# A change to a kernel

A Trainium2 kernel in raw Bass. Each change is traced through the code before it is run; then its result is given, and at the end why.

## The inputs

From the reference program:

~~~python
D_MODEL = 2048
BATCH = 1
SEQ = 256
DEPTH = 1
DIFF_HEADS = 8
DIFF_D = 64
NSA_HEADS = 8
NSA_KV = 2
NSA_GROUP = NSA_HEADS // NSA_KV
NSA_DK = 128
NSA_DV = 128
CMP_LEN = 32
CMP_STRIDE = 16
CMP_HIDDEN = 256
SLC_LEN = 64
SLC_TOPK = 16
WINDOW = 512
N_BUCKETS = 32
MAX_DISTANCE = 128
D_FF = 5632
CONV_W = 3
Q_BLOCK = 128
EPS = 1e-6
NEG = -1e30
FORCE = 1e30
TINY = 1e-30
DIFF_QK = DIFF_HEADS * 2 * DIFF_D
DIFF_V = DIFF_HEADS * 2 * DIFF_D
NSA_Q = NSA_HEADS * NSA_DK
NSA_K = NSA_KV * NSA_DK
NSA_V = NSA_KV * NSA_DV
N_GATES = NSA_HEADS * 3
SPLIT_SIZES = (DIFF_QK, DIFF_QK, DIFF_V, NSA_Q, NSA_K, NSA_V, NSA_K, NSA_V, NSA_K, NSA_V, N_GATES)
IN_COLS = 2 * DIFF_QK + DIFF_V + NSA_Q + 3 * (NSA_K + NSA_V) + N_GATES
MIX_WIDTH = DIFF_HEADS * 2 * DIFF_D + NSA_HEADS * NSA_DV
ATTN_WIDTH = D_MODEL // 2
HEAD_DIM = 64
N_Q_HEADS = ATTN_WIDTH // HEAD_DIM
N_KV_HEADS = 2
GROUP = N_Q_HEADS // N_KV_HEADS
KV_WIDTH = N_KV_HEADS * HEAD_DIM
WINDOW_2 = 128
BLOCK = 128
def setup_inputs(seed=0):
    out = dict(first_inputs(seed))
    for name, value in second_inputs(seed + 1).items():
        if name != "x":
            out[name + "_2"] = value
    return out
def setup_inputs(seed=0):
    import zlib
    import numpy as np
    out = dict(_drawn_inputs(seed))
    spreads = {}
    factors = {'lambda_q2': 8.0,
     'cmp_pos_k': 8.0,
     'conv_b': 5.884,
     'rnn_lb_logits_2': 8.0,
     'rnn_norm_gain_2': 3.908}
    for name, (base, spread) in spreads.items():
        noise = np.random.default_rng([zlib.crc32(name.encode()), seed]).standard_normal(out[name].shape)
        drawn = base * np.exp(spread * noise) if base else spread * noise
        out[name] = __import__('jax').numpy.asarray(drawn.astype(out[name].dtype))
    for name, factor in factors.items():
        out[name] = (out[name] * factor).astype(out[name].dtype)
    return out
~~~

## The kernel

This version passes the check below. Parts that the changes do not touch are left out, as marked.

~~~python
import math
import numpy as np
import concourse.bass as bass
from concourse import mybir
from contextlib import ExitStack
F32 = mybir.dt.float32
F32R = mybir.dt.float32r
ALU = mybir.AluOpType
ACT = mybir.ActivationFunctionType
AX = mybir.AxisListType
P = 128
D = 2048
S = 256
TT = S // P
# ... lines 15 to 17 left out
TINY = 1e-30
HD = 8
HN = 8
NKV = 2
GATES = HN * 3
NB_BUCKETS = 32
CMP_LEN, CMP_STRIDE, HID = 32, 16, 256
NC = (S - CMP_LEN) // CMP_STRIDE + 1
LAM_INIT = 0.8 - 0.6 * math.exp(0.0)
C_DQ, C_DK, C_DV, C_NQ = 0, 1024, 2048, 3072
C_KC, C_VC, C_KS, C_VS, C_KW, C_VW, C_G = 4096, 4352, 4608, 4864, 5120, 5376, 5632
# ... lines 29 to 32 left out
C_QA, C_KA, C_VA, C_QR, C_FR, C_IR, C_GR = 0, 1024, 1152, 1280, 2304, 3328, 4352
IN2 = 5376
SK = 384
LEVELS = (64, 32, 16, 8, 4, 2, 1)
STAGES = 8
SPLITS = 4
TILE = 1024
NW = 512
TC = TILE // NW
FW = 256
FC = TILE // FW
FT = 2 * KC // FC
class Gemm:
    def __init__(self, kind, first, blocks, tiles, acc=0):
        self.kind, self.first, self.blocks, self.tiles, self.acc = kind, first, blocks, tiles, acc
# ... lines 48 to 53 left out
    for name, kind, blocks, tiles in order:
# ... lines 55 to 93 left out
    for n, ln in enumerate(LEVELS):
# ... lines 95 to 106 left out
def build(nc, w, out, scratch):
    G = plan()
    ctx = ExitStack()
    sems = {}
    def ev(name):
        if name not in sems:
            sems[name] = ctx.enter_context(nc.semaphore(name))
        return sems[name]
    with ctx:
        def sb(name, shape, dt=F32, on=ctx):
            return on.enter_context(nc.sbuf_tensor(name, shape, dt))
        stage = sb("stage", [P, STAGES, TILE])
# ... lines 119 to 121 left out
        ident = sb("ident", [P, P])
# ... lines 123 to 135 left out
        QT = sb("QT", [P, 32, S], F32, mixer1)
        proj = sb("proj", [P, TT, IN1], F32, mixer1)
        bias = sb("bias", [P, 16, SK], F32, mixer1)
        work = sb("work", [P, 3072], F32, mixer1)
        gates = sb("gates", [P, TT, GATES], F32, mixer1)
        mixer1.close()
        scores = work[:, 0:4 * SK].rearrange("p (a m k) -> p a m k", a=2, m=2)
        probs = work[:, 4 * SK:6 * SK].rearrange("p (a k) -> p a k", a=2)
        probsT = work[:, 6 * SK:8 * SK].rearrange("p (a k) -> p a k", a=2)
# ... lines 145 to 149 left out
        hot = work[0:NB_BUCKETS, 1024:1024 + SK]
        flip = work[:, 1536:1664]
        urow = work[0:16, 2048:2048 + SK]
        blocks = grow[:, 0:2 * CMP_LEN * NKV * NC].rearrange("p (v l g c) -> p v l g c", v=2, l=CMP_LEN, g=NKV)
        w2 = proj[:, 0, C_KC:C_KC + 512].rearrange("p (v a n) -> p v a n", v=2, a=2)
        hid = proj[:, 1, C_KC:C_KC + 4 * 2 * NC].rearrange("p (v a c) -> p v a c", v=2, a=2)
        kcT = proj[:, 1, C_KC + 128:C_KC + 128 + 2 * NC]
        vc = proj[0:NC, 1, C_KC + 192:C_KC + 192 + NKV * P].rearrange("p (g d) -> p g d", g=NKV)
# ... lines 158 to 164 stand in the diff
        far = sb("far", [P, SK], F32, mixer2)
        scores2 = sb("scores2", [P, 2, SK], F32, mixer2)
        probsT2 = sb("probsT2", [P, 2, SK], F32, mixer2)
        sinks = sb("sinks", [P, 2, HA], F32, mixer2)
        sums = sb("sums", [P, 9, P], F32, mixer2)
# ... lines 170 to 195 left out
        PS = ctx.enter_context(nc.psum_tensor("PS", [P, 8, 512], F32))
        ln = {"dve": 0, "act": 0, "pool": 0}
        def then(eng, name, ins):
            ln[name] += 1
            ins.then_inc(ev("self_" + name), 1)
            eng.wait_ge(ev("self_" + name), ln[name])
        GAIN = {"n1": 0, "n2": 16, "n3": 32, "n4": 48, "attn": 64, "subln": 72, "rnn": 73, "one": 74}
        C_LB = 76
        def gain_of(turn, c):
            if turn == "mix1":
                at = GAIN["subln"] if c < HD else GAIN["one"]
            elif turn == "mix2":
                at = GAIN["attn"] + c if c < 8 else GAIN["rnn"]
            else:
                at = GAIN[turn] + c
            return cols[:, at:at + 1]
        def src_of(turn, t, c):
            if turn == "mix1":
                at = C_DQ + c * P if c < HD else C_NQ + (c - HD) * P
                return proj[:, t, at:at + P]
            if turn == "mix2":
                at = C_QA + c * P if c < 8 else C_IR + (c - 8) * P
# ... lines 218 to 229 left out
        def used(n):
            return n + SPLITS
# ... lines 232 to 261 left out
        def _(sp):
            def tile_in(slot, n, src, dst):
                sp.wait_ge(ev("lo_done"), n + 1)
                sp.dma_start(dst, src).then_inc(ev(f"landed{slot}"), 16)
# ... lines 266 to 281 left out
            def feat(name):
                m, c0, other, step = UP[name]
                with sp.Fori(0, G[name].blocks) as i:
                    for j in range(FT):
                        q, kh = j // (FT // 2), j % (FT // 2)
                        src = m[kh * FC * P:(kh + 1) * FC * P, bass.ds(i * step + (c0 + q * other), FW)]
# ... lines 288 to 290 left out
            for j in range(G["cmp"].tiles):
                m = (w["cmp_k_w1"], w["cmp_v_w1"])[j // 8][0]
                r = (j % 8) * FC * P
                tile_in(j % STAGES, G["cmp"].first + j, m[r:r + FC * P, :].rearrange("(c p) n -> p c n", p=P),
                        stage[:, j % STAGES, :].rearrange("p (c n) -> p c n", c=FC))
# ... lines 296 to 311 left out
        def _(pool):
# ... lines 313 to 315 left out
            pool.dma_start(ident[:, :], w["ident"]).then_inc(ev("ident_in"), 16)
# ... lines 317 to 322 left out
            pool.dma_start(vecs[0:CMP_LEN, 1, :], w["cmp_pos_k"][0]).then_inc(ev("vecs_in"), 16)
            pool.dma_start(vecs[CMP_LEN:2 * CMP_LEN, 1, :], w["cmp_pos_v"][0]).then_inc(ev("vecs_in"), 16)
# ... lines 325 to 327 left out
            for j, nm in enumerate(("lambda_q1", "lambda_q2", "lambda_k1", "lambda_k2")):
                pool.dma_start(lamv[:, j, :], w[nm][0:1, :].broadcast_to((P, 64))).then_inc(ev("lam_in"), 16)
# ... lines 330 to 332 left out
            pool.wait_ge(ev("scratch_out"), 16)
            pool.dma_start(hankel, bass.AP(scratch.tensor, 0, [[1, P], [SK, 16], [1, S]])).then_inc(ev("hankel_in"), 16)
            pool.wait_ge(ev("half_set"), 1)
            def inv_sqrt(n, dst, src, k):
# ... lines 337 to 348 stand in the diff
                    for a in range(2):
# ... lines 350 to 356 stand in the diff
            inv_sqrt(4, small[:, 4:6], small[:, 2:4], 2)
            pool.wait_ge(ev("g_lo"), 1 + 22)
            pool.dma_start(grow[:, :], w["post_ffn_norm"][0:1, :].broadcast_to((P, D))).then_inc(ev("grow_in"), 16)
            inv_sqrt(5, small[:, 4:6], small[:, 2:4], 2)
            pool.wait_ge(ev("resid"), 4)
            pool.dma_start(grow[:, :], w["mix_post_gain_2"][0:1, :].broadcast_to((P, D))).then_inc(ev("grow_in"), 16)
            pool.dma_start(far[:, :], w["far"]).then_inc(ev("mix2_in"), 16)
            pool.dma_start(sinks[:, 0, :], w["attn_sinks_2"][0:1, :].broadcast_to((P, HA))).then_inc(ev("mix2_in"), 16)
# ... lines 365 to 368 left out
            for n in range(HR * TT):
# ... lines 370 to 372 left out
                if t == 0:
                    if h >= 1:
                        pool.wait_ge(ev("cross_mm"), h)
                    pool.tensor_tensor(kcross[:, :], fac[:, 7, :], key, ALU.mult).then_inc(ev("kcross_done"), 1)
                if n >= 1:
                    pool.wait_ge(ev("att_mm"), n)
                many = key.rearrange("p (o t) -> p o t", o=1).broadcast_to((P, 7, P))
                pool.tensor_tensor(kf[:, 0:7, :], fac[:, 0:7, :], many, ALU.mult).then_inc(ev("kf"), 1)
            inv_sqrt(7, small[:, 4:6], small[:, 2:4], 2)
            inv_sqrt(8, hstat[:, 2, :], hstat[:, 1, :], 16)
            inv_sqrt(9, small[:, 4:6], small[:, 2:4], 2)
            inv_sqrt(10, small[:, 4:6], small[:, 2:4], 2)
            pool.wait_ge(ev("g_lo"), 1 + 22 + 16)
# ... lines 386 to 391 stand in the diff
            squares = [PS[:, 4 * t:4 * t + 4, :].rearrange("p b n -> p (b n)") for t in range(TT)]
            def tok(name, dst):
                g = G[name]
                def tile(i, b, j, n):
                    s = b * g.tiles + j
                    wd = TC * (width(name, b) if i is None else NW)
                    act.wait_ge(ev("tile_used"), used(n - SPLITS + 1))
                    act.wait_ge(ev(f"landed{s % STAGES}"), turn_at(name, i, s))
                    nc.scalar.activation(whi[:, s % SPLITS, 0:wd], stage[:, s % STAGES, 0:wd], ACT.Copy)\
                        .then_inc(ev("hi_done"), 1)
                def take(i, b):
                    col, nb, bank, wd = place(name, i, b)
                    act.wait_ge(ev("tile_used"), used((nb + 1) * g.tiles + g.first))
# ... lines 405 to 409 left out
                if dst is not None:
                    act.wait_ge(ev("acc_free"), 2 + g.acc + g.blocks)
# ... lines 412 to 420 left out
            def feat(name, conv):
                g = G[name]
                gT = gT1 if conv else gT2
                def tiles(i, js):
                    for j in js:
                        act.wait_ge(ev("tile_used"), used(i * FT + (g.first + j - SPLITS + 1)))
                        act.wait_ge(ev(f"landed{j}"), i * 16 + (g.first // STAGES + 1) * 16)
                        nc.scalar.activation(whi[:, j % SPLITS, :], stage[:, j, :], ACT.Copy).then_inc(ev("hi_done"), 1)
                def low_sums(i, s):
                    act.wait_ge(ev("tile_used"), used(i * FT + (g.first + FT)))
                    nc.scalar.activation(lowsum, PS[:, 4 * s:4 * s + 4, S:2 * S], ACT.Copy).then_inc(ev("low_out"), 1)
# ... lines 432 to 440 left out
                def high_parts(i):
                    if conv:
                        act.wait_ge(ev("conv_done"), i + (g.acc + 1))
                        nc.scalar.activation(lowsum[:, 0:2, :], post[:, 0:2, :], ACT.Gelu_apprx_tanh).then_inc(ev("gelu"), 1)
# ... lines 445 to 447 left out
                    nc.scalar.activation(gT[:, span(i * k, k), 0:S], post[:, 0:k, :], ACT.Copy).then_inc(ev("g_hi"), 1)
# ... lines 449 to 464 left out
                if conv:
                    first_tap(g.blocks - 1)
                high_parts(g.blocks - 1)
            act.sem_inc(ev("begun"), 1)
            act.wait_ge(ev("x_in"), 16)
            sum_squares(x, yacc)
            split_turned("n1")
            act.wait_ge(ev("lam_dot"), 1)
# ... lines 473 to 496 stand in the diff
                        for q, (lo, hi) in enumerate(((0, P), (P, SK))):
                            last = nc.scalar.activation(scores[:, s % 2, m, lo:hi], scores[:, s % 2, m, lo:hi], ACT.Exp,
                                                        bias=stat[:, s % 2, 2 * m + q:2 * m + q + 1],
                                                        accum_out=stat[:, s % 2, 4 + 2 * m + q:5 + 2 * m + q])
                    last.then_inc(ev("exp1"), 1)
                if s >= 2:
# ... lines 503 to 509 stand in the diff
                last = nc.scalar.activation(work[:, n * P:(n + 1) * P], proj[:, t, C_DQ + h * P:C_DQ + (h + 1) * P], ACT.Square,
                                            accum_out=hstat[:, 0, n:n + 1])
            last.then_inc(ev("hssq"), 1)
            split_turned("mix1")
# ... lines 514 to 522 left out
            act.wait_ge(ev("acc_free"), 2 + G["down1b"].acc + 4)
# ... lines 524 to 540 left out
            for n in range(4):
                act.wait_ge(ev("logf_mm"), n + 1)
                nc.scalar.activation(logf[:, n // 2, 4 * (n % 2):4 * (n % 2) + 4, :].rearrange("p a b -> p (a b)"),
                                     PS[:, n, :], ACT.Copy).then_inc(ev("logf_out"), 1)
            for s in range(HA + 2):
# ... lines 546 to 552 left out
                if s >= 2:
# ... lines 554 to 556 left out
                    nc.scalar.activation(probsT2[:, s % 2, :], PS[:, 2 + s % 2, 0:SK], ACT.Copy).then_inc(ev("pt_out2"), 1)
            def cross_out(h):
# ... lines 559 to 561 left out
                nc.scalar.activation(crossT[:, :], PS[:, 4, 0:P], ACT.Copy).then_inc(ev("cross_out"), 1)
# ... lines 563 to 569 left out
            for n in range(NR + 2):
                if n < NR:
# ... lines 572 to 575 left out
                    nc.scalar.activation(fac.rearrange("p a b -> p (a b)"), PS[:, 0:2, :].rearrange("p a b -> p (a b)"),
                                         ACT.Exp).then_inc(ev("fac"), 1)
# ... lines 578 to 600 left out
        def _(dve):
# ... lines 602 to 611 left out
                    dve.wait_ge(ev("tile_used"), used((nb + 1) * g.tiles + g.first))
# ... lines 613 to 617 left out
            def feat(name, conv):
                g = G[name]
                gT = gT1 if conv else gT2
                def tiles(i, js):
# ... lines 622 to 650 left out
                def low_parts(i):
                    k = 2 if conv else 4
                    dve.wait_ge(ev("g_hi"), i + (g.acc + 1))
                    nc.vector.tensor_tensor(gT[:, span(i * k, k), S:2 * S], post[:, 0:k, :],
                                            gT[:, span(i * k, k), 0:S].bitcast(F32), ALU.subtract).then_inc(ev("g_lo"), 1)
# ... lines 656 to 676 left out
            def mean_square(k, src, dst, count, ready, n):
                dve.wait_ge(ev(ready), n)
                nc.vector.tensor_scalar(dst, src, 1.0 / count, EPS, ALU.mult, ALU.add).then_inc(ev("var"), 1)
# ... lines 680 to 685 left out
            def split_turned(turn):
                for c in range(KC):
                    dve.wait_ge(ev("acthi_" + turn), c // 2 * 2 + 2)
                    nc.vector.scalar_tensor_tensor(actT[:, c, S:2 * S], PS[:, c // 2, (c % 2) * S:(c % 2 + 1) * S],
                                                   gain_of(turn, c), actT[:, c, 0:S].bitcast(F32),
                                                   ALU.mult, ALU.subtract).then_inc(ev("actlo_" + turn), 1)
            def residual(k, n, gain):
# ... lines 693 to 695 left out
                for t in range(TT):
                    then(dve, "dve", nc.vector.scalar_tensor_tensor(yacc[:, t, :], yacc[:, t, :], small[:, 4 + t:5 + t],
                                                                    grow[:, :], ALU.mult, ALU.mult))
                    nc.vector.tensor_tensor(x[:, t, :], x[:, t, :], yacc[:, t, :], ALU.add).then_inc(ev("resid"), 1)
            def me(ins):
                then(dve, "dve", ins)
            dve.sem_inc(ev("lo_done"), STAGES)
            dve.sem_inc(ev("acc_free"), 2)
            dve.sem_inc(ev("pre_done"), 2)
            dve.sem_inc(ev("g_lo"), 1)
            dve.wait_ge(ev("urow_mm"), 1)
            nc.vector.memset(urow[:, S:SK], NEG).then_inc(ev("urow"), 1)
            nc.vector.tensor_copy(urow[:, 0:S], PS[0:16, 5, 0:S]).then_inc(ev("urow"), 1)
# ... lines 709 to 720 left out
            nc.vector.tensor_reduce(small[:, 8:10], lamv[:, 0:2, :], AX.X, ALU.add).then_inc(ev("lam_dot"), 1)
# ... lines 722 to 728 left out
            for t in range(TT):
                nc.vector.tensor_scalar(yacc[:, t, :], x[:, t, :], small[:, 4 + t:5 + t], None, ALU.mult)\
                    .then_inc(ev("normed"), 1)
            split_turned("n1")
            dve.wait_ge(ev("early_exp"), 1)
            me(nc.vector.tensor_tensor(small[:, 12:13], small[:, 11:12], small[:, 10:11], ALU.subtract))
            me(nc.vector.tensor_scalar(small[:, 12:13], small[:, 12:13], LAM_INIT, None, ALU.subtract))
            me(nc.vector.tensor_tensor(lbs[:, 32:40], lbs[:, 16:24], lbs[:, 24:32], ALU.add))
            me(nc.vector.reciprocal(lbs[:, 32:40], lbs[:, 32:40]))
# ... lines 738 to 788 stand in the diff
                    dve.wait_ge(ev("pt_mm1"), s - 1)
                head = s if s < HD else HD + (s - HD) // 2
                maps = 2 if s < HD else 1
                b = bias[:, head:head + 1, :].broadcast_to((P, maps, SK))
                me(nc.vector.tensor_tensor(scores[:, s % 2, 0:maps, :], PS[:, 2 * (s % 2):2 * (s % 2) + maps, 0:SK], b, ALU.add))
                nm = stat[:, s % 2, 0:4].rearrange("p (m q) -> p m q", q=2)
                nc.vector.tensor_reduce(nm[:, 0:maps, 0], scores[:, s % 2, 0:maps, 0:P], AX.X, ALU.max, negate=True)
                nc.vector.tensor_reduce(nm[:, 0:maps, 1], scores[:, s % 2, 0:maps, P:SK], AX.X, ALU.max, negate=True)\
                    .then_inc(ev("max1"), 1)
            def weigh(s):
# ... lines 799 to 802 left out
                if s < HD:
# ... lines 804 to 810 left out
                    for q, (lo, hi) in enumerate(((0, P), (P, SK))):
                        last = nc.vector.scalar_tensor_tensor(probs[:, s % 2, lo:hi], scores[:, s % 2, 1, lo:hi],
                                                              st[:, 10 + q:11 + q], probs[:, s % 2, lo:hi],
                                                              ALU.mult, ALU.add)
                    last.then_inc(ev("probs1"), 1)
                else:
                    r = s - HD
                    g = gates[:, :, :].rearrange("p t (h b) -> p h t b", b=3)[:, r // 2, :, 1 + r % 2]
# ... lines 819 to 842 stand in the diff
            for t in range(TT):
                o = proj[:, t, C_DQ:C_DQ + HD * P].rearrange("p (h d) -> p h d", h=HD)
                nc.vector.tensor_tensor(o, o, r[:, :, t, :].broadcast_to((P, HD, P)), ALU.mult).then_inc(ev("mixed1"), 1)
            split_turned("mix1")
            tok("out1", False)
            residual(2, 3, 1)
            me(nc.vector.memset(pre[:, :, 0:2], 0.0))
# ... lines 850 to 854 left out
            dve.wait_ge(ev("acc_free"), 2 + G["down1b"].acc)
# ... lines 856 to 860 left out
            dve.wait_ge(ev("acc_free"), 2 + G["in2"].acc + G["in2"].blocks)
            for v in range(NKV):
                src = proj2[:, :, C_KA + v * 64:C_KA + (v + 1) * 64]
# ... lines 864 to 866 left out
            for m, n in enumerate(TURN2):
                if m % 2:
                    dve.wait_ge(ev("qt2_mm"), m + 1)
                    nc.vector.tensor_scalar(QT2[:, 2 * n:2 * n + 2, :].rearrange("p c s -> p (c s)"), PS[:, m % 8, :],
                                            64 ** -0.5 if n < 4 else 1.0, None, ALU.mult).then_inc(ev("qt2_d"), 1)
# ... lines 872 to 879 left out
            nc.vector.tensor_tensor(gr, gr, sig_g, ALU.mult).then_inc(ev("f_done"), 1)
            dve.wait_ge(ev("ln_done"), 1)
            nc.vector.tensor_scalar(QT2[:, 24:32, :], QT2[:, 24:32, :], -1.0, 1.0, ALU.mult, ALU.add).then_inc(ev("key_done"), 1)
# ... lines 883 to 914 left out
            for n in range(NR + 1):
                if n < NR:
# ... lines 917 to 921 left out
                    nc.vector.tensor_tensor(qf, fac, q, ALU.mult).then_inc(ev("qf"), 1)
# ... lines 923 to 950 left out
            dve.wait_ge(ev("acc_free"), 2 + G["down2b"].acc)
# ... lines 952 to 954 left out
        def _(pe):
            def tok(name, lhs, first=0):
                g, pairs = G[name], PAIRS[name]
                T = g.tiles
                def one(i, b, base):
                    _, nb, bank, wd = place(name, i, b)
                    pe.wait_ge(ev("acc_free"), nb + (g.acc + 1))
                    for j in range(T):
                        s = (b * T + j) % SPLITS
                        pe.wait_ge(ev("lo_done"), base + (j + 1 + STAGES))
# ... lines 965 to 973 left out
                        last.then_inc(ev("tile_used"), 1)
# ... lines 975 to 980 left out
            def feat(name):
                g = G[name]
                with pe.Fori(0, g.blocks // 2) as r:
                    for s in range(2):
                        i = r * 2 + s
                        pe.wait_ge(ev("pre_done"), i + (g.acc + 1))
                        for j in range(FT):
                            pe.wait_ge(ev("lo_done"), i * FT + (g.first + j + 1 + STAGES))
                            for c in range(FC):
                                k = j % (FT // 2) * FC + c
                                for f in range(2):
                                    o = PS[:, 4 * s + 2 * (j // (FT // 2)) + f, :]
                                    at = slice(c * FW + f * P, c * FW + (f + 1) * P)
# ... lines 994 to 996 left out
                            last.then_inc(ev("tile_used"), 1)
            def turn(name, ready, n):
                pe.wait_ge(ev(ready), n)
                for c in range(KC):
                    for t in range(TT):
                        at = (c % 2) * S + t * P
# ... lines 1003 to 1007 left out
            pe.sem_inc(ev("tile_used"), SPLITS)
            pe.wait_ge(ev("tab_in"), 32)
            nc.tensor.matmul(PS[0:16, 5, 0:SK], tab, hot, start=True, stop=True).then_inc(ev("urow_mm"), 1)
# ... lines 1011 to 1023 left out
                                 start=True, stop=True).then_inc(ev("bias_mm"), 1)
            pe.wait_ge(ev("bias_done"), 8)
            turn("n1", "normed", 2)
            acts("n1")
            tok("in1", actT)
# ... lines 1029 to 1089 stand in the diff
                h, kind = (s - HD) // 2, (s - HD) % 2
                g = h // (HN // NKV)
                return [(QT[:, 16 + h, :], QT[:, 28 + 2 * kind + g, :])], (C_VS, C_VW)[kind] + g * P
            for s in range(NBR + 3):
                if s < NBR:
                    if s >= 2:
                        pe.wait_ge(ev("max1"), s - 1)
                    for m, (q, k) in enumerate(branch(s)[0]):
# ... lines 1098 to 1119 stand in the diff
                        .then_inc(ev("pv_mm1"), 1)
            pe.wait_ge(ev("o_out1"), NBR)
            turn("mix1", "mixed1", 2)
            acts("mix1")
            tok("out1", actT)
# ... lines 1125 to 1129 left out
            pe.wait_ge(ev("acc_free"), 2 + G["down1a"].acc + 4)
# ... lines 1131 to 1136 left out
            pe.wait_ge(ev("acc_free"), 2 + G["in2"].acc + G["in2"].blocks)
            pe.wait_ge(ev("kdup"), 1)
            for m, n in enumerate(TURN2):
                if m >= 8:
                    pe.wait_ge(ev("qt2_d" if m % 2 else "qt2_a"), (m - 8) // 2 + 1)
                for c in range(2):
                    for t in range(TT):
                        if n == 4:
                            src = kdup[:, t, c, :, :].rearrange("p u d -> p (u d)")
                        else:
                            at = C_QA + (2 * n + c) * P if n < 4 else C_QR + (2 * n + c - 16) * P
                            src = proj2[:, t, at:at + P]
# ... lines 1149 to 1160 left out
            for s in range(HA + 3):
                if s < HA:
# ... lines 1163 to 1167 left out
                    nc.tensor.matmul(PS[:, s % 2, P:SK], q[:, P:S], k[:, 0:S], start=True, stop=True).then_inc(ev("log_mm2"), 1)
# ... lines 1169 to 1176 left out
                if s >= 3:
# ... lines 1178 to 1182 left out
                    pt, o = probsT2[:, r % 2, :], PS[:, 6 + r % 2, :]
# ... lines 1184 to 1264 left out
~~~

## The check

Each version is built for the chip and then run in the instruction-level simulator with its race detector on. The run must end, and the outputs must be finite and agree with the reference within bounds. A version can fail by a data race, a semaphore race, a deadlock, NaN or inf, wrong values, a read of memory that it has not written, or a refusal by the build. The simulator fills memory that was never written with NaN and refuses most reads of bytes that still belong to an earlier tile.

## Change 1, to the kernel above

~~~diff
--- before.py
+++ after.py
@@ -158,7 +158,7 @@
         pcs = proj[:, 0, C_DK:C_DK + HN * TT * NC].rearrange("p (h t c) -> p h t c", h=HN, t=TT)
         keepc = proj[:, 0, C_DK + 256:C_DK + 256 + 2 * TT * NC].rearrange("p (a t c) -> p a t c", a=2, t=TT)
         cst = proj[:, 0, C_DK + 384:C_DK + 384 + 3 * HN * TT].rearrange("p (a h t) -> p a h t", a=3, h=HN)
-        pcT = work[0:NC, 0:2048].rearrange("p (n q) -> p n q", n=HN * TT)
+        pcT = probs[0:NC, :, 0:P]
         mixer2 = ExitStack()
         QT2 = sb("QT2", [P, 32, S], F32, mixer2)
         proj2 = sb("proj2", [P, TT, IN2], F32, mixer2)
@@ -337,12 +337,10 @@
                 pool.wait_ge(ev("var"), n)
                 pool.tensor_tensor(dst, src, half[:, 0:1].broadcast_to((P, k)), ALU.pow).then_inc(ev("rstd"), 1)
             inv_sqrt(1, small[:, 4:6], small[:, 2:4], 2)
-            pool.wait_ge(ev("qt_a"), 8)
-            pool.wait_ge(ev("qt_d"), 8)
+            pool.wait_ge(ev("qt_a"), 1)
+            pool.wait_ge(ev("qt_d"), 1)
             for j, nm in enumerate(("cmp_k_w2", "cmp_v_w2")):
                 pool.dma_start(w2[:, j, :, :], w[nm][0].rearrange("(a p) n -> p a n", p=P)).then_inc(ev("w2_in"), 16)
-            pool.dma_start(keepc[:, 0, :, :], w["cmp_keep"]).then_inc(ev("keep_in"), 16)
-            pool.dma_start(keepc[:, 1, :, :], w["cmp_drop"]).then_inc(ev("keep_in"), 16)
             pool.wait_ge(ev("cols"), 1)
             for v in range(2):
                 for g in range(NKV):
@@ -350,7 +348,11 @@
                         src = QT[:, 24 + 2 * v + g, 16 * a:16 * a + 16 * NC].rearrange("p (c b) -> p b c", b=16)
                         add = posT[:, v, 16 * a:16 * a + 16].rearrange("p (b o) -> p b o", o=1).broadcast_to((P, 16, NC))
                         pool.tensor_tensor(blocks[:, v, 16 * a:16 * a + 16, g, :], src, add, ALU.add).then_inc(ev("blocks_done"), 1)
-            pool.wait_ge(ev("hid_mm"), 2)
+            pool.wait_ge(ev("qt_a"), 8)
+            pool.wait_ge(ev("qt_d"), 8)
+            pool.dma_start(keepc[:, 0, :, :], w["cmp_keep"]).then_inc(ev("keep_in"), 16)
+            pool.dma_start(keepc[:, 1, :, :], w["cmp_drop"]).then_inc(ev("keep_in"), 16)
+            pool.wait_ge(ev("tile_used"), used(G["cmp"].first + G["cmp"].tiles))
             pool.dma_start(grow[:, :], w["post_mix_norm"][0:1, :].broadcast_to((P, D))).then_inc(ev("grow_in"), 16)
             inv_sqrt(2, hstat[:, 2, :], hstat[:, 1, :], 16)
             inv_sqrt(3, small[:, 4:6], small[:, 2:4], 2)
@@ -386,6 +388,9 @@
             pool.dma_start(grow[:, :], w["mlp_post_gain_2"][0:1, :].broadcast_to((P, D))).then_inc(ev("grow_in"), 16)
             inv_sqrt(11, small[:, 4:6], small[:, 2:4], 2)
         NBR = HD + 2 * HN
+        def bank_of(first, r):
+            return first if r <= HD else first + 2 * (r % 2)
+        TURN1 = [12, 13] + list(range(12)) + [14, 15]
         TURN2 = [0, 1, 2, 3, 4, 8, 9, 10, 11, 12, 13, 14, 15]
         @block.scalar
         def _(act):
@@ -473,24 +478,22 @@
             nc.scalar.activation(small[:, 10:12], small[:, 8:10], ACT.Exp)
             nc.scalar.activation(lbs[:, 16:32], lbs[:, 0:16], ACT.Exp).then_inc(ev("early_exp"), 1)
             tok("in1", proj)
-            for n in range(0, 16, 2):
-                act.wait_ge(ev("qt_mm"), n + 1)
+            for m in range(0, 16, 2):
+                n = TURN1[m]
+                act.wait_ge(ev("qt_mm"), m + 1)
                 root = 64 ** -0.5 if n < 4 else P ** -0.5 if 8 <= n < 12 else 1.0
-                nc.scalar.activation(QT[:, 2 * n:2 * n + 2, :].rearrange("p c s -> p (c s)"), PS[:, n % 8, :], ACT.Copy,
+                nc.scalar.activation(QT[:, 2 * n:2 * n + 2, :].rearrange("p c s -> p (c s)"), PS[:, m % 8, :], ACT.Copy,
                                      scale=root).then_inc(ev("qt_a"), 1)
             nc.scalar.activation(gates[:, :, :], proj[:, :, C_G:C_G + GATES], ACT.Sigmoid).then_inc(ev("gates_done"), 1)
-            for v in range(2):
-                act.wait_ge(ev("hid_mm"), v + 1)
-                nc.scalar.activation(hid[:, v, :, :], PS[:, 2 * v:2 * v + 2, 0:2 * NC], ACT.Gelu_apprx_tanh).then_inc(ev("hid_done"), 1)
-            act.wait_ge(ev("tile_used"), used(G["cmp"].first + G["cmp"].tiles))
-            act.sem_inc(ev("hi_done"), G["cmp"].tiles)
-            act.wait_ge(ev("cmp_shift"), 1)
-            nc.scalar.activation(pcs, pcs, ACT.Exp).then_inc(ev("cmp_exp"), 1)
-            for n in range(4):
-                act.wait_ge(ev("pct_mm"), n + 1)
-                nc.scalar.activation(pcT[:, 4 * n:4 * n + 4, :].rearrange("p a b -> p (a b)"), PS[0:NC, n, :], ACT.Copy)\
-                    .then_inc(ev("pct_out"), 1)
+            def compress(s):
+                if s in (4, 8):
+                    v = s // 4 - 1
+                    act.wait_ge(ev("tile_used"), used(G["cmp"].first + STAGES * (v + 1)))
+                    nc.scalar.activation(hid[:, v, :, :], PS[:, 6:8, 0:2 * NC], ACT.Gelu_apprx_tanh).then_inc(ev("hid_done"), 1)
+                if s == 8:
+                    act.sem_inc(ev("hi_done"), G["cmp"].tiles)
             for s in range(NBR + 2):
+                compress(s)
                 if s < NBR:
                     act.wait_ge(ev("max1"), s + 1)
                     for m in range(2 if s < HD else 1):
@@ -503,7 +506,13 @@
                     act.wait_ge(ev("pt_mm1"), s - 1)
                     if s >= 4:
                         act.wait_ge(ev("pv_mm1"), s - 3)
-                    nc.scalar.activation(probsT[:, s % 2, :], PS[:, 4 + s % 2, 0:SK], ACT.Copy).then_inc(ev("pt_out1"), 1)
+                    last = nc.scalar.activation(probsT[:, s % 2, :], PS[:, bank_of(4, s - 2), 0:SK], ACT.Copy)
+                    if s - 2 >= HD:
+                        last = nc.scalar.activation(pcT[:, s % 2, :], PS[0:NC, bank_of(4, s - 2), SK:SK + P], ACT.Copy)
+                    last.then_inc(ev("pt_out1"), 1)
+                if s == 9:
+                    act.wait_ge(ev("cmp_shift"), 1)
+                    nc.scalar.activation(pcs, pcs, ACT.Exp).then_inc(ev("cmp_exp"), 1)
             act.wait_ge(ev("o_out1"), NBR)
             for n in range(HD * TT):
                 h, t = n // TT, n % TT
@@ -738,51 +747,45 @@
             me(nc.vector.tensor_tensor(lbs[:, 32:40], lbs[:, 16:24], lbs[:, 32:40], ALU.mult))
             me(nc.vector.tensor_scalar(lbs[:, 40:48], lbs[:, 32:40], -1.0, 1.0, ALU.mult, ALU.add))
             tok("in1", False)
-            for n in range(1, 16, 2):
-                dve.wait_ge(ev("qt_mm"), n + 1)
+            for m in range(1, 16, 2):
+                n = TURN1[m]
+                dve.wait_ge(ev("qt_mm"), m + 1)
                 root = 64 ** -0.5 if n < 4 else P ** -0.5 if 8 <= n < 12 else 1.0
-                nc.vector.tensor_scalar(QT[:, 2 * n:2 * n + 2, :].rearrange("p c s -> p (c s)"), PS[:, n % 8, :], root, None,
+                nc.vector.tensor_scalar(QT[:, 2 * n:2 * n + 2, :].rearrange("p c s -> p (c s)"), PS[:, m % 8, :], root, None,
                                         ALU.mult).then_inc(ev("qt_d"), 1)
-            for j in range(G["cmp"].tiles):
-                dve.wait_ge(ev("tile_used"), used(G["cmp"].first + j + 1))
-                dve.sem_inc(ev("lo_done"), 1)
-            dve.wait_ge(ev("kc_mm"), 1)
-            nc.vector.tensor_copy(kcT, PS[:, 4, 0:2 * NC])
-            nc.vector.tensor_copy(vc, PS[0:NC, 5, 0:NKV * P].rearrange("p (g d) -> p g d", g=NKV)).then_inc(ev("kc_out"), 1)
-            dve.wait_ge(ev("keep_in"), 32)
-            dve.wait_ge(ev("gates_done"), 1)
-            dve.wait_ge(ev("cmp_mm"), 1)
-            every = PS[:, 6, 0:256].rearrange("p (h t c) -> p h t c", h=HN, t=TT)[:, :, :, 0:NC]
-            for t in range(TT):
-                keep_t = keepc[:, 0, t, :].rearrange("p (o c) -> p o c", o=1).broadcast_to((P, HN, NC))
-                last = nc.vector.tensor_tensor(pcs[:, :, t, :], every[:, :, t, :], keep_t, ALU.mult)
-            me(last)
-            for t in range(TT):
-                drop_t = keepc[:, 1, t, :].rearrange("p (o c) -> p o c", o=1).broadcast_to((P, HN, NC))
-                last = nc.vector.tensor_tensor(pcs[:, :, t, :], pcs[:, :, t, :], drop_t, ALU.add)
-            me(last)
             flat_h = cst.rearrange("p a h t -> p a (h t)")
             flat_p = pcs.rearrange("p h t c -> p (h t) c")
             def wide(k):
                 return flat_h[:, k, :].rearrange("p (n o) -> p n o", o=1).broadcast_to((P, HN * TT, NC))
-            me(nc.vector.tensor_reduce(flat_h[:, 0, :], flat_p, AX.X, ALU.max))
-            nc.vector.tensor_tensor(flat_p, flat_p, wide(0), ALU.subtract).then_inc(ev("cmp_shift"), 1)
-            dve.wait_ge(ev("cmp_exp"), 1)
-            for t in range(TT):
-                keep_t = keepc[:, 0, t, :].rearrange("p (o c) -> p o c", o=1).broadcast_to((P, HN, NC))
-                last = nc.vector.tensor_tensor(pcs[:, :, t, :], pcs[:, :, t, :], keep_t, ALU.mult)
-            me(last)
-            me(nc.vector.tensor_reduce(flat_h[:, 1, :], flat_p, AX.X, ALU.add))
-            me(nc.vector.tensor_scalar(flat_h[:, 1, :], flat_h[:, 1, :], TINY, None, ALU.max))
-            me(nc.vector.reciprocal(flat_h[:, 1, :], flat_h[:, 1, :]))
-            gate0 = gates[:, :, :].rearrange("p t (h b) -> p h t b", b=3)[:, :, :, 0]
-            me(nc.vector.tensor_tensor(cst[:, 2, :, :], cst[:, 1, :, :], gate0, ALU.mult))
-            nc.vector.tensor_tensor(flat_p, flat_p, wide(2), ALU.mult).then_inc(ev("cmp_probs"), 1)
-            for h in range(HN):
-                dve.wait_ge(ev("cmp_pv"), h // 2 + 1)
-                o = PS[:, 4 + h // 2, (h % 2) * S:(h % 2 + 1) * S].rearrange("p (t d) -> p t d", t=TT)
-                last = nc.vector.tensor_copy(proj[:, :, C_NQ + h * P:C_NQ + (h + 1) * P], o)
-            last.then_inc(ev("cmp_out"), 1)
+            def masked(src, k, op):
+                for t in range(TT):
+                    mask = keepc[:, k, t, :].rearrange("p (o c) -> p o c", o=1).broadcast_to((P, HN, NC))
+                    last = nc.vector.tensor_tensor(pcs[:, :, t, :], src[:, :, t, :], mask, op)
+                me(last)
+            def compressed(s):
+                if s == 9:
+                    dve.wait_ge(ev("kc_mm"), 1)
+                    nc.vector.tensor_copy(kcT, PS[:, 7, 0:2 * NC])
+                    nc.vector.tensor_copy(vc, PS[0:NC, 7, 2 * P:4 * P].rearrange("p (g d) -> p g d", g=NKV)).then_inc(ev("kc_out"), 1)
+            def compressed_scores(s):
+                if s == 9:
+                    dve.wait_ge(ev("keep_in"), 32)
+                    dve.wait_ge(ev("cmp_mm"), 1)
+                    masked(PS[:, 7, 0:256].rearrange("p (h t c) -> p h t c", h=HN, t=TT)[:, :, :, 0:NC], 0, ALU.mult)
+                    masked(pcs, 1, ALU.add)
+                    me(nc.vector.tensor_reduce(flat_h[:, 0, :], flat_p, AX.X, ALU.max))
+                    nc.vector.tensor_tensor(flat_p, flat_p, wide(0), ALU.subtract).then_inc(ev("cmp_shift"), 1)
+            def compressed_probs(s):
+                if s == 10:
+                    dve.wait_ge(ev("cmp_exp"), 1)
+                    dve.wait_ge(ev("gates_done"), 1)
+                    masked(pcs, 0, ALU.mult)
+                    me(nc.vector.tensor_reduce(flat_h[:, 1, :], flat_p, AX.X, ALU.add))
+                    me(nc.vector.tensor_scalar(flat_h[:, 1, :], flat_h[:, 1, :], TINY, None, ALU.max))
+                    me(nc.vector.reciprocal(flat_h[:, 1, :], flat_h[:, 1, :]))
+                    gate0 = gates[:, :, :].rearrange("p t (h b) -> p h t b", b=3)[:, :, :, 0]
+                    me(nc.vector.tensor_tensor(cst[:, 2, :, :], cst[:, 1, :, :], gate0, ALU.mult))
+                    nc.vector.tensor_tensor(flat_p, flat_p, wide(2), ALU.mult).then_inc(ev("cmp_probs"), 1)
             def front(s):
                 dve.wait_ge(ev("log_mm1"), s + 1)
                 if s >= 2:
@@ -819,24 +822,35 @@
                     nc.vector.tensor_tensor(weights[:, s % 4, :], st[:, 8:10], g, ALU.mult).then_inc(ev("probs1"), 1)
             def take_out(s):
                 dve.wait_ge(ev("pv_mm1"), s + 1)
-                o = PS[:, 6 + s % 2, 0:S].rearrange("p (t d) -> p t d", t=TT)
+                o = PS[:, bank_of(5, s), 0:3 * P].rearrange("p (t d) -> p t d", t=3)
                 if s < HD:
-                    nc.vector.tensor_copy(proj[:, :, C_DQ + s * P:C_DQ + (s + 1) * P], o).then_inc(ev("o_out1"), 1)
+                    nc.vector.tensor_copy(proj[:, :, C_DQ + s * P:C_DQ + (s + 1) * P], o[:, 0:TT, :]).then_inc(ev("o_out1"), 1)
                     return
-                h = (s - HD) // 2
-                for t in range(TT):
-                    at = proj[:, t, C_NQ + h * P:C_NQ + (h + 1) * P]
-                    last = nc.vector.scalar_tensor_tensor(at, o[:, t, :], weights[:, s % 4, t:t + 1], at, ALU.mult, ALU.add)
-                last.then_inc(ev("o_out1"), 1)
+                h, mine = (s - HD) // 2, (s - HD) % 2
+                at = [proj[:, t, C_NQ + h * P:C_NQ + (h + 1) * P] for t in range(TT)]
+                wt = weights[:, s % 4, :]
+                ln["dve"] += 1
+                if mine == 0:
+                    nc.vector.tensor_copy(at[0], o[:, 2, :]).then_inc(ev("self_dve"), 1)
+                    nc.vector.tensor_scalar(at[1], o[:, 1, :], wt[:, 1:2], None, ALU.mult)
+                else:
+                    nc.vector.tensor_tensor(at[1], o[:, 2, :], at[1], ALU.add).then_inc(ev("self_dve"), 1)
+                    nc.vector.scalar_tensor_tensor(at[0], o[:, 0, :], wt[:, 0:1], at[0], ALU.mult, ALU.add)
+                dve.wait_ge(ev("self_dve"), ln["dve"])
+                nc.vector.scalar_tensor_tensor(at[mine], o[:, mine, :], wt[:, mine:mine + 1], at[mine], ALU.mult, ALU.add)\
+                    .then_inc(ev("o_out1"), 1)
                 dve.wait_ge(ev("o_out1"), s + 1)
             weights = small[:, 16:24].rearrange("p (s t) -> p s t", s=4)
             for s in range(NBR + 3):
+                compressed(s)
+                compressed_probs(s)
                 if s < NBR:
                     front(s)
                 if 1 <= s <= NBR:
                     weigh(s - 1)
                 if s >= 3:
                     take_out(s - 3)
+                compressed_scores(s)
             mean_square(0, hstat[:, 0, :], hstat[:, 1, :], P, "hssq", 1)
             dve.wait_ge(ev("rstd"), 2)
             r = hstat[:, 2, :].rearrange("p (h t o) -> p h t o", t=TT, o=1)
@@ -1029,61 +1043,57 @@
             pe.wait_ge(ev("acc_free"), 2 + G["in1"].blocks)
             COLS = ([C_DQ + c * P for c in range(8)] + [C_DK + c * P for c in range(8)] + [C_NQ + c * P for c in range(8)]
                     + [c0 + g * P for c0 in (C_KC, C_VC, C_KS, C_KW) for g in range(NKV)])
-            for n in range(16):
-                if n >= 8:
-                    pe.wait_ge(ev("qt_d" if n % 2 else "qt_a"), (n - 8) // 2 + 1)
+            for m, n in enumerate(TURN1):
+                if m >= 8:
+                    pe.wait_ge(ev("qt_d" if m % 2 else "qt_a"), (m - 8) // 2 + 1)
                 for c in range(2):
                     for t in range(TT):
                         at = COLS[2 * n + c]
-                        last = nc.tensor.transpose(PS[:, n % 8, c * S + t * P:c * S + (t + 1) * P],
+                        last = nc.tensor.transpose(PS[:, m % 8, c * S + t * P:c * S + (t + 1) * P],
                                                    proj[:, t, at:at + P], ident[:, :])
                 last.then_inc(ev("qt_mm"), 1)
             pe.wait_ge(ev("qt_a"), 8)
             pe.wait_ge(ev("qt_d"), 8)
-            for v in range(2):
-                pe.wait_ge(ev("blocks_done"), 4 * (v + 1))
-                for j in range(STAGES):
-                    n = G["cmp"].first + STAGES * v + j
-                    pe.wait_ge(ev(f"landed{j}"), 16 * (n // STAGES + 1))
-                    for l in range(FC):
+            def compress(s):
+                g = G["cmp"]
+                if 1 <= s <= g.tiles // 2:
+                    pe.wait_ge(ev("tile_used"), used(g.first + 2 * s))
+                    pe.sem_inc(ev("lo_done"), 2)
+                if s < g.tiles // 2:
+                    v = s // 4
+                    pe.wait_ge(ev("blocks_done"), 4 * (v + 1))
+                    if v:
+                        pe.wait_ge(ev("hid_done"), 1)
+                    for j in (2 * s, 2 * s + 1):
+                        pe.wait_ge(ev(f"landed{j % STAGES}"), 16 * ((g.first + j) // STAGES + 1))
+                        for l in range(FC):
+                            k = FC * (j % STAGES) + l
+                            for a in range(2):
+                                at = stage[:, j % STAGES, l * HID + a * P:l * HID + (a + 1) * P]
+                                last = nc.tensor.matmul(PS[:, 6 + a, 0:2 * NC], at,
+                                                        blocks[:, v, k, :, :].rearrange("p g c -> p (g c)"),
+                                                        start=k == 0, stop=k == CMP_LEN - 1)
+                        last.then_inc(ev("tile_used"), 1)
+                if s == 8:
+                    pe.wait_ge(ev("w2_in"), 32)
+                    pe.wait_ge(ev("hid_done"), 2)
+                    for a in range(2):
+                        nc.tensor.matmul(PS[:, 7, 0:2 * NC], w2[:, 0, a, :], hid[:, 0, a, :], start=a == 0, stop=a == 1)
+                    for g in range(NKV):
                         for a in range(2):
-                            k = FC * j + l
-                            last = nc.tensor.matmul(PS[:, 2 * v + a, 0:2 * NC], stage[:, j, l * HID + a * P:l * HID + (a + 1) * P],
-                                                    blocks[:, v, k, :, :].rearrange("p g c -> p (g c)"),
-                                                    start=k == 0, stop=k == CMP_LEN - 1)
-                    last.then_inc(ev("tile_used"), 1)
-                pe.wait_ge(ev("tile_used"), used(n + 1))
-                pe.sem_inc(ev("hid_mm"), 1)
-            pe.wait_ge(ev("w2_in"), 32)
-            pe.wait_ge(ev("hid_done"), 1)
-            for a in range(2):
-                nc.tensor.matmul(PS[:, 4, 0:2 * NC], w2[:, 0, a, :], hid[:, 0, a, :], start=a == 0, stop=a == 1)
-            pe.wait_ge(ev("hid_done"), 2)
-            for g in range(NKV):
-                for a in range(2):
-                    last = nc.tensor.matmul(PS[0:NC, 5, g * P:(g + 1) * P], hid[:, 1, a, g * NC:(g + 1) * NC], w2[:, 1, a, :],
-                                            start=a == 0, stop=a == 1)
-            last.then_inc(ev("kc_mm"), 1)
-            pe.wait_ge(ev("kc_out"), 1)
-            for n in range(HN * TT):
-                h, t = n // TT, n % TT
-                g = h // (HN // NKV)
-                last = nc.tensor.matmul(PS[:, 6, n * 16:n * 16 + NC], QT[:, 16 + h, t * P:(t + 1) * P],
-                                        kcT[:, g * NC:(g + 1) * NC], start=True, stop=True)
-            last.then_inc(ev("cmp_mm"), 1)
-            pe.wait_ge(ev("cmp_probs"), 1)
-            for n in range(HN * TT):
-                last = nc.tensor.transpose(PS[0:NC, n // 4, (n % 4) * P:(n % 4 + 1) * P], pcs[:, n // TT, n % TT, :], ident[:, :])
-                if n % 4 == 3:
-                    last.then_inc(ev("pct_mm"), 1)
-            for n in range(HN * TT):
-                h = n // TT
-                pe.wait_ge(ev("pct_out"), n // 4 + 1)
-                last = nc.tensor.matmul(PS[:, 4 + n // 4, (n % 4) * P:(n % 4 + 1) * P], pcT[:, n, :], vc[:, h // (HN // NKV), :],
-                                        start=True, stop=True)
-                if n % 4 == 3:
-                    last.then_inc(ev("cmp_pv"), 1)
-            pe.wait_ge(ev("cmp_out"), 1)
+                            last = nc.tensor.matmul(PS[0:NC, 7, (2 + g) * P:(3 + g) * P], hid[:, 1, a, g * NC:(g + 1) * NC],
+                                                    w2[:, 1, a, :], start=a == 0, stop=a == 1)
+                    last.then_inc(ev("kc_mm"), 1)
+                if s == 9:
+                    pe.wait_ge(ev("kc_out"), 1)
+                    for n in range(HN * TT):
+                        h, t = n // TT, n % TT
+                        g = h // (HN // NKV)
+                        last = nc.tensor.matmul(PS[:, 7, n * 16:n * 16 + NC], QT[:, 16 + h, t * P:(t + 1) * P],
+                                                kcT[:, g * NC:(g + 1) * NC], start=True, stop=True)
+                    last.then_inc(ev("cmp_mm"), 1)
+                if s == 10:
+                    pe.wait_ge(ev("cmp_probs"), 1)
             def branch(s):
                 if s < HD:
                     return [(QT[64 * m:64 * m + 64, s, :], QT[64 * m:64 * m + 64, 8 + s, :]) for m in range(2)], C_DV + s * P
@@ -1098,22 +1108,27 @@
                         nc.tensor.matmul(PS[:, 2 * (s % 2) + m, 0:P], q[:, 0:P], k[:, 0:P], start=True, stop=True)
                         last = nc.tensor.matmul(PS[:, 2 * (s % 2) + m, P:SK], q[:, P:S], k[:, 0:S], start=True, stop=True)
                     last.then_inc(ev("log_mm1"), 1)
+                compress(s)
                 if 2 <= s < NBR + 2:
                     r = s - 2
                     pe.wait_ge(ev("probs1"), r + 1)
-                    if r >= 2:
-                        pe.wait_ge(ev("pt_out1"), r - 1)
+                    if r >= 1:
+                        pe.wait_ge(ev("pt_out1"), r if r <= HD else r - 1)
                     src = probs[:, r % 2, :] if r < HD else scores[:, r % 2, 0, :]
                     for b in range(3):
-                        last = nc.tensor.transpose(PS[:, 4 + r % 2, b * P:(b + 1) * P], src[:, b * P:(b + 1) * P], ident[:, :])
+                        last = nc.tensor.transpose(PS[:, bank_of(4, r), b * P:(b + 1) * P], src[:, b * P:(b + 1) * P], ident[:, :])
+                    if r >= HD:
+                        last = nc.tensor.transpose(PS[0:NC, bank_of(4, r), SK:SK + P], pcs[:, (r - HD) // 2, (r - HD) % 2, :], ident[:, :])
                     last.then_inc(ev("pt_mm1"), 1)
                 if s >= 3:
                     r = s - 3
                     pe.wait_ge(ev("pt_out1"), r + 1)
-                    if r >= 2:
-                        pe.wait_ge(ev("o_out1"), r - 1)
+                    if r >= 1:
+                        pe.wait_ge(ev("o_out1"), r if r <= HD else r - 1)
                     v = branch(r)[1]
-                    pt, o = probsT[:, r % 2, :], PS[:, 6 + r % 2, :]
+                    pt, o = probsT[:, r % 2, :], PS[:, bank_of(5, r), :]
+                    if r >= HD:
+                        nc.tensor.matmul(o[:, 2 * P:3 * P], pcT[:, r % 2, :], vc[:, (r - HD) // HN, :], start=True, stop=True)
                     nc.tensor.matmul(o[:, 0:P], pt[:, 0:P], proj[:, 0, v:v + P], start=True, stop=True)
                     nc.tensor.matmul(o[:, P:2 * P], pt[:, P:2 * P], proj[:, 0, v:v + P], start=True, stop=False)
                     nc.tensor.matmul(o[:, P:2 * P], pt[:, 2 * P:3 * P], proj[:, 1, v:v + P], start=False, stop=True)\
~~~

### Trace

1. Diff inventory.
   - `pcT` shrinks from `work[0:NC, 0:2048]` to `probs[0:NC, :, 0:P]`, two slots.
   - Pool waits `qt_a`/`qt_d` ≥ 1 before the w2 DMAs and block adds, moves the `keepc` DMAs behind 8/8, and gates `grow` by `tile_used`, not `hid_mm`.
   - `bank_of` and `TURN1` are new.
   - ACT: QT drains reordered; `compress(s)` at s = 4 and 8; a second copy to `pcT`; Exp of `pcs` at s = 9.
   - DVE: the `lo_done` increments and the serial compressed branch go; hooks at s = 9 and 10 replace them; `take_out` adds the compressed product.
   - PE: transposes in `TURN1` order; `compress` spread over s = 0..10 in banks 6 and 7; one added transpose and matmul for r ≥ 8.

2. `TURN1`. m = 0 is n = 12, the KC columns (`COLS` 24, 25), and m = 1 is n = 13, the VC columns. Even positions hold even n, so ACT takes eight and DVE eight. At m = 8, bank 0 returns; PE waits `qt_a` ≥ 1, the drain of m = 0. At m = 15 it waits `qt_d` ≥ 4, the drain of m = 7. `QT[:, 2 * n:...]` and `root` still use n.

3. Is the early w2 DMA safe? It covers `proj[:, 0, 4096:4608]`, exactly KC and VC. Their only printed readers are the transposes of n = 12 and 13, which precede `qt_mm` 1 and 2, hence `qt_a` 1 and `qt_d` 1. The adds read QT 24..27, written by those two drains. `keepc` overlays DK columns and keeps its 8/8 waits. Earlier users of `grow`, if any, are left out. The later `grow` DMA waits for all 16 cmp tiles, so `blocks` has been read.

4. PE cmp tiles. FC = 4; s = 0 handles tiles 0 and 1, with k = 0..7; s = 3 ends v = 0 at k = 31. `start=k == 0` opens a group per bank 6 and 7. Matmuls between go to banks 0 to 5, so no start flag clears an open group's bits; the Trainium skill's PSUM page limits that clearing to one bank and its quadrants. At s = 4 PE waits `hid_done` 1 before restarting those banks. ACT's compress(4) waits `used(first + 8)`, attached to matmuls, hence real completion.

5. Does `lo_done` starve the loader? Its initial value is 8, so cmp tile 8 needs tile 0 released. PE adds 2 at s = 1 after `used(first + 2)`; tile 8 is needed at s = 4. Tile 15 needs tile 7, released at s = 4, used at s = 7. At s = 8 the last 2 arrive, a total of 16. Can DVE and PE increments mix under one wait? PE already waited for in1's last `lo_done`, and DVE's next increments come in out1, behind PE's branch products. The order is fixed. ACT adds 16 to `hi_done` at s = 8, also before out1.

6. Hand run of the hook cycle.
   - ACT s = 8 needs only iteration 7: `max1` 8 and `pt_mm1` 6, both from work PE issued by its s = 7. It then raises `hid_done` 2.
   - PE s = 8 resumes and raises `kc_mm`.
   - DVE s = 9 begins after take_out(5), which needs `pv_mm1` 6 from PE s = 8. It copies kcT and vc and raises `kc_out`.
   - PE s = 9 has issued logits 9, waits `kc_out`, writes scores, then transposes r = 7.
   - DVE front(9) waits `pt_mm1` 8, from that step; `compressed(s)` precedes front, so there is no cycle.
   - DVE ends s = 9 with `cmp_shift`; ACT s = 9 has done its own Exp and r = 7, then exponentiates `pcs`.
   - DVE s = 10 raises `cmp_probs`; PE s = 10, with logits 10 issued, proceeds to r = 8.
   The chain closes with every producer ahead of its waiter.

7. The tighter single-bank waits. PE r = 1 waits `pt_out1` 1, given by ACT s = 2, which needs `pt_mm1` 1. PE pv r = 1 at s = 4 waits `o_out1` 1, from DVE s = 3, needing `pv_mm1` 1 from PE s = 3. For r = 8 both waits are 8, the drain of r = 7. Then r = 9 uses banks 6 and 7 with waits of 8, r = 10 uses 4 and 5 with waits of 9 (r = 8 drained), r = 11 waits 10. At r = 23 the wait is 22, covering r = 21 in the same bank.

8. Are banks 6 and 7 free at r = 9? Bank 6 was last read by ACT's second Gelu, before `hid_done` 2. Bank 7 was last read by DVE's masked multiply, before `cmp_probs`, which PE awaited at s = 10; pv r = 9 is at s = 12. Within bank 7, the kc result uses columns 0..29 and vc 256..511; each accumulating pair is consecutive, and `kc_out` precedes the scores.

9. `pcT` over `probs`. Slot 0 is first written by ACT at s = 10, after `pt_mm1` 9; the last reader of probs slot 0 is transpose r = 6, and its writer preceded that. Slot 1 at s = 11 follows r = 7 likewise. The visible r ≥ 8 branch of `weigh` writes only `weights`, and PE reads `scores`. Slot reuse at s = 12 waits `pv_mm1` 9, after r = 8 was consumed. The matmul has K = 15 rows at partition 0 for both `pcT` and `vc`; `(r - HD) // HN` gives group 0 for r - HD = 0..7, heads 0..3, as required.

10. PSUM columns for r ≥ 8. The added transpose fills `SK:SK+P` = 384..511 on 15 partitions, inside one bank. ACT's two copies run in its queue and only the second raises `pt_out1`; the Trainium skill calls the ScalarE queue strict FIFO. In the output bank the compressed product fills 256..383 with start and stop at once; the pair on 128..255 stays consecutive.

11. `take_out` arithmetic. mine = 0 (r = 8): at[0] is set to the compressed t = 0 product, at[1] to o1·w1, then at[0] gains o0·w0 after the `self_dve` wait. mine = 1 (r = 9): at[1] gains compressed t = 1, at[0] gains o0·w0, then at[1] gains o1·w1. The sum is all three gated branches. The read of at[1] at r = 9 follows the `o_out1` 9 wait, which a later DVE instruction raised. One PSUM input per instruction; the masks and sums also keep to that.

12. Removed waits. `gates_done` is now waited at s = 10, while weigh(8) reads `gates` at s = 9. Is that a race? ACT's sigmoid precedes all the branch Exps in its FIFO. The opening lines of weigh, where an `exp1` wait would be, are left out; but front(8) needs `pt_mm1` 7, hence PE's transpose r = 6, and that waits `pt_out1` 6, raised by an ACT instruction after the sigmoid. So gates are complete. The lost `cmp_out` wait guarded old banks; banks 0..5 are now clear by `qt_a`/`qt_d` 8. Leftover waits on `hid_mm` do not appear in the printed lines.

13. Weighing. The riskiest new access is weigh(8) reading `gates` before the explicit wait, closed by ACT's order and `pt_out1`; next is the reuse of bank 7, closed by `pe.wait_ge(ev("cmp_probs"), 1)`. No fault was found in slots, values or waits, so the forecast is that the version passes, with residual doubt over unseen lines.

Verdict before the run: it passes the check (chance of passing: 87 in 100).

### Result

The version passed the check.

## Why change 1 passed

A near version deadlocked:

~~~text
DeadlockException: Deadlock detected!
simulate(): machine quiescent with 15 timeline(s) still parked — deadlock:
  Core 0: PE waits for DVE, DVE waits for PE.
  The program has branches, so an instruction said to be still to come may never run.
  Core 0: PE is stuck at I-9116 (EventSemaphore, just before kernel.py:1117): cmp_probs (Sem206) is 0 and must be >= 1. DVE I-5599 (TensorTensor, kernel.py:787) would add 1, but comes 10 instructions after I-5582, where DVE is stuck.
  Core 0: DVE is stuck at I-5582 (TensorTensor, kernel.py:795): pt_mm1 (Sem150) 
~~~

From that version to this one (the hunks that bear on the fault; 7 others are left out):

~~~diff
--- before.py
+++ after.py
@@ -775,5 +776,5 @@
                     me(nc.vector.tensor_reduce(flat_h[:, 0, :], flat_p, AX.X, ALU.max))
                     nc.vector.tensor_tensor(flat_p, flat_p, wide(0), ALU.subtract).then_inc(ev("cmp_shift"), 1)
-            def compress_then(s):
+            def compressed_probs(s):
                 if s == 10:
                     dve.wait_ge(ev("cmp_exp"), 1)
@@ -842,12 +843,13 @@
             weights = small[:, 16:24].rearrange("p (s t) -> p s t", s=4)
             for s in range(NBR + 3):
-                compress_first(s)
+                compressed(s)
+                compressed_probs(s)
                 if s < NBR:
                     front(s)
-                compress_then(s)
                 if 1 <= s <= NBR:
                     weigh(s - 1)
                 if s >= 3:
                     take_out(s - 3)
+                compressed_scores(s)
             mean_square(0, hstat[:, 0, :], hstat[:, 1, :], P, "hssq", 1)
             dve.wait_ge(ev("rstd"), 2)
~~~

The likeliest break is the position of the `cmp_probs` work relative to `front(10)`. PE's `compress(10)` waits `cmp_probs` 1 ahead of transpose r = 8, which raises `pt_mm1` to 9. DVE's `front(10)` waits for `pt_mm1` 9, since `s - 1` is 9. So DVE must raise `cmp_probs` before it enters `front(10)`. The passing code does: `compressed_probs(s)` stands ahead of `front(s)`. Its own input, `cmp_exp`, comes from ACT at the end of s = 9, which asks nothing of `front(10)`.

The near version called the same function, then `compress_then(s)`, after `front(s)`. Its message fits exactly. PE is stuck on `cmp_probs`, 0 where 1 is needed. DVE is stuck at I-5582 on `pt_mm1`, and I-5599, which would raise `cmp_probs`, is still to come on DVE. PE waits for DVE's later instruction and DVE for PE's later one. The printed text stops before the `pt_mm1` value; 9 follows from the code.

The rule comes from the code and the message: an engine reaches its increments in program order, so an increment behind a wait that depends on it never runs.

On a chip. No chip run of this version is shown, and a pass in the simulator leaves that open.

The trace in hindsight. Step 6 decided it, incompletely: it checked `compressed(s)` before `front(9)`, but for the real risk wrote only "DVE s = 10 raises `cmp_probs`", never placing `compressed_probs(s)` before `front(10)` and its `pt_mm1` 9 wait.

False: step 6, "needs only iteration 7: `max1` 8 and `pt_mm1` 6". Iteration 7 also waits `pv_mm1` 4, and `compress(8)` waits `used(G["cmp"].first + 16)`; PE posts those by s = 7, so the chain still closes.

Steps 3, 5 and 12 touch left-out lines (earlier `grow` users, out1's increments, the opening of `weigh`). The pass settles those doubts in the simulator only.

To carry over. When serial work is spread over a software-pipelined loop, place each engine's new raise and wait inside its iteration, and check that no raise stands behind a wait whose producer, on the other engine, is itself behind that raise.
